# A change to a kernel

A Trainium2 kernel in Tile. Each change is traced through the code before it is run; then its result is given, and at the end why.

## The inputs

From the reference program:

~~~python
D_MODEL = 1024
BATCH = 1
SEQ = 1024
DEPTH = 1
GRID_W = 64
NA_HEAD_DIM = 64
NA_WIDTH = D_MODEL // 2
NA_HEADS = NA_WIDTH // NA_HEAD_DIM
NA_KH = 8
NA_KW = 16
GLA_HEADS = 4
GLA_VAL_WIDTH = D_MODEL - NA_WIDTH
GLA_DV = GLA_VAL_WIDTH // GLA_HEADS
GLA_DK = GLA_DV // 2
GLA_KEY_WIDTH = GLA_HEADS * GLA_DK
GLA_GATE_RANK = 16
GLA_GATE_NORM = 16.0
GLA_CHUNK = 64
D_MIX = NA_WIDTH + GLA_VAL_WIDTH
D_FF = 4 * D_MODEL
IN_SPLITS = [NA_WIDTH, NA_WIDTH, NA_WIDTH,
             GLA_KEY_WIDTH, GLA_KEY_WIDTH, GLA_VAL_WIDTH, GLA_VAL_WIDTH,
             GLA_GATE_RANK, GLA_GATE_RANK]
D_IN = sum(IN_SPLITS)
EPS = 1e-6
kernel_name = "hybrid_natten_gla_encoder_block"
_drawn_inputs = setup_inputs
def setup_inputs(seed: int = 0) -> dict:
    key = jax.random.key(seed)
    ks = jax.random.split(key, 16)
    nrm = lambda k, shape, s: jax.random.normal(k, shape, jnp.float32) * s
    L = DEPTH
    return {
        "x": nrm(ks[0], (BATCH, SEQ, D_MODEL), 1.0),
        "ln_mix_g": 1.0 + nrm(ks[1], (L, D_MODEL), 0.02),
        "w_in": nrm(ks[2], (L, D_MODEL, D_IN), D_MODEL ** -0.5),
        "na_rpb": nrm(ks[3], (L, NA_HEADS, 2 * NA_KH - 1, 2 * NA_KW - 1), 0.02),
        "gla_gate_up_fwd": nrm(ks[4], (L, GLA_GATE_RANK, GLA_KEY_WIDTH), GLA_GATE_RANK ** -0.5),
        "gla_gate_bias_fwd": nrm(ks[5], (L, GLA_KEY_WIDTH), 0.1),
        "gla_gate_up_bwd": nrm(ks[6], (L, GLA_GATE_RANK, GLA_KEY_WIDTH), GLA_GATE_RANK ** -0.5),
        "gla_gate_bias_bwd": nrm(ks[7], (L, GLA_KEY_WIDTH), 0.1),
        "gla_norm_g": 1.0 + nrm(ks[8], (L, GLA_DV), 0.02),
        "w_out": nrm(ks[9], (L, D_MIX, D_MODEL), D_MIX ** -0.5),
        "ln_ff_g": 1.0 + nrm(ks[10], (L, D_MODEL), 0.02),
        "w_ff1": nrm(ks[11], (L, D_MODEL, D_FF), D_MODEL ** -0.5),
        "w_ff2": nrm(ks[12], (L, D_FF, D_MODEL), D_FF ** -0.5),
        "ln_final_g": 1.0 + nrm(ks[13], (D_MODEL,), 0.02),
    }
def setup_inputs(seed=0):
    import zlib
    import numpy as np
    out = dict(_drawn_inputs(seed))
    spreads = {}
    factors = {'ln_mix_g': 2.951,
     'na_rpb': 41.136,
     'gla_gate_bias_fwd': 4.035,
     'gla_gate_bias_bwd': 4.263,
     'gla_norm_g': 6.445,
     'ln_ff_g': 10.278,
     'ln_final_g': 7.498}
    for name, (base, spread) in spreads.items():
        noise = np.random.default_rng([zlib.crc32(name.encode()), seed]).standard_normal(out[name].shape)
        drawn = base * np.exp(spread * noise) if base else spread * noise
        out[name] = __import__('jax').numpy.asarray(drawn.astype(out[name].dtype))
    for name, factor in factors.items():
        out[name] = (out[name] * factor).astype(out[name].dtype)
    return out
~~~

## The kernel

This version passes the check below. Parts that the changes do not touch are left out, as marked.

~~~python
from contextlib import ExitStack
import numpy as np
import concourse.bass as bass
import concourse.tile as tile
from concourse import mybir
from concourse._compat import with_exitstack
from concourse.masks import make_identity
F32 = mybir.dt.float32
F32R = mybir.dt.float32r
U32 = mybir.dt.uint32
AF = mybir.ActivationFunctionType
ALU = mybir.AluOpType
PSUM = bass.MemoryType.PSUM
DRAM = bass.MemoryType.DRAM
P = 128
D = 1024
T = 1024
H = 512
NK = D // P
ROWS, COLS = 16, 64
NB = 8
CW = 8
NH = 8
GH = 4
CH = 64
NCH = T // CH
FF = 4096
FCH = 4
EPS = 1e-6
LNSH = 2.0 ** -44
NEG = -1.0e36
GLA_PRE = 11
GLA_MID = 7
GLA_LATE = 8
GLA_FILL = (
    (17, 4, 3, 3, 5, 3, 2, 3, 6, 0, 3),
    (8, 2, 5, 2, 4, 2, 3, 3, 5, 0, 4),
    (10, 4, 3, 4, 4, 3, 4, 3, 6, 0, 2),
    (13, 3, 3, 4, 3, 2, 3, 3, 3, 0, 7),
)
FILL_ORDER = (('v', 0), ('r', 0), ('v', 1), ('q', 1), ('r', 1), ('v', 2), ('v', 3), ('r', 3), ('r', 2), ('n', 0))
SOON = 200
SOON_W = 100
SOON_O = 100
SOON_V = 50
NA_PRE = 8
NA_LATE = 4
NA_NEXT = 1
NA_FILL = (
# ... lines 50 to 54 left out
WARM = 8
@with_exitstack
def block_kernel(ctx, tc, xT, g_mix, w_in, w_z, rpb, na_mask, gu, gb, g_gla, sel_f, sel_b,
                 rst, w_out, g_ff, w1, w2, g_fin, out):
    nc = tc.nc
    V, S, DMA, G = nc.vector, nc.scalar, nc.sync, nc.gpsimd
    L = "left"
    R = "right"
    pool = lambda name, side, bufs=1: tc.tile_pool(name=name, bufs=bufs, side=side)
    ps = ctx.enter_context(tc.tile_pool(name="ps", bufs=2, space=PSUM))
    dr = ctx.enter_context(tc.tile_pool(name="dr", bufs=1, space=DRAM))
    cst = ctx.enter_context(pool("cst", L))
    ctx.enter_context(pool("padl", L)).tile([P, 16], F32, tag="padl", name="padl")
    stg_stack = ExitStack()
    stg = stg_stack.enter_context(pool("stg", L, 2))
    ctx.enter_context(pool("padr", R)).tile([P, 24], F32, tag="padr", name="padr")
    def bank(tag, name):
        return ps.tile([P, H], F32, tag=tag, name=name)
    ident = cst.tile([P, P], F32, tag="ident", name="ident")
    make_identity(nc, ident)
    ones = cst.tile([P, P], F32, tag="ones", name="ones")
    V.memset(ones, 1.0)
    gmix = cst.tile([P, NK], F32, tag="gmix", name="gmix")
    gff = cst.tile([P, NK], F32, tag="gff", name="gff")
    gfin = cst.tile([P, NK], F32, tag="gfin", name="gfin")
    ggla = cst.tile([P, 1], F32, tag="ggla", name="ggla")
    gbs = cst.tile([P, GH], F32, tag="gbs", name="gbs")
# ... lines 82 to 84 left out
    small = cst.tile([P, 8], F32, tag="small", name="small")
# ... lines 86 to 92 left out
        def matmul(self, *args, **kw):
            m = nc.tensor.matmul(*args, **kw)
            tc.keep_in_program_order(m)
            return m
        def transpose(self, *args, **kw):
            tc.keep_in_program_order(nc.tensor.transpose(*args, **kw))
    PE = Ordered()
    class Fill:
        def __init__(self):
            self.gens, self.lates = [], []
        def add(self, gen, name=None):
            self.gens.append((gen, name))
        def later(self, steps, do, name):
            self.lates.append([steps, do, name])
        def step(self):
            try:
                next(self.gens[0][0])
            except StopIteration:
                self.gens.pop(0)
                return 0
            for t in self.lates:
                t[0] -= 1
            while self.lates and self.lates[0][0] <= 0:
                self.lates.pop(0)[1]()
            return 1
        def run(self, steps=1 << 30):
            while steps > 0 and self.gens:
                steps -= self.step()
        def at(self, table, *place):
            for i in place:
                table = table[i]
            self.run(table)
        def until(self, name):
            while any(n == name for _, n in self.gens):
                self.step()
            while any(t[2] == name for t in self.lates):
                self.lates.pop(0)[1]()
    def weights(block, eng=None):
        with tc.high_priority(offset=SOON_W):
            wf = stg.tile([P, D], F32, tag="wf", name="wf")
            DMA.dma_start(wf, block)
            wh = stg.tile([P, D], F32R, tag="wh", name="wh")
            wl = stg.tile([P, D], F32R, tag="wl", name="wl")
            S.copy(wh, wf)
            S.activation(wl, wh.bitcast(F32), AF.Copy, scale=-1.0)
            G.dma_start(wl, block, accum_op=ALU.add)
            return wh, wl
    def split(wf, eng=None, steps=1):
        wh = stg.tile([P, D], F32R, tag="wh", name="wh")
        wl = stg.tile([P, D], F32R, tag="wl", name="wl")
        for i in range(steps):
            c = slice(i * D // steps, (i + 1) * D // steps)
            S.copy(wh[:, c], wf[:, c])
            (eng or V).tensor_tensor(wl[:, c], wf[:, c], wh[:, c].bitcast(F32), op=ALU.subtract)
        return wh, wl
    def product(dst, w, xh, xl, ks=range(NK), woff=0, first=True, last=True):
        wh, wl = w
        for k in ks:
            a = wh[:, woff + k * P: woff + (k + 1) * P]
            b = wl[:, woff + k * P: woff + (k + 1) * P]
            h, l = xh(k), xl(k)
            PE.matmul(dst, a, h, start=first and k == ks[0], stop=False)
            PE.matmul(dst, a, l, start=False, stop=False)
            PE.matmul(dst, b, h, start=False, stop=last and k == ks[-1])
            yield
    def run(gen):
        for _ in gen:
            pass
    def rstd_from(v, scale, wk, tag, n, tmp=None, bufs=1, y=None, split=False):
        if y is None:
            y = wk.tile([P, n], F32, tag=tag + "y", name=tag + "y")
        t = wk.tile([P, n], F32, tag=tmp or tag + "t", name=tag + "t", bufs=bufs)
        S.activation(t, v, AF.Ln, bias=epsb, scale=scale * LNSH)
        S.activation(y, t, AF.Exp, bias=expb, scale=-0.5)
        u = wk.tile([P, n], F32, tag=tmp or tag + "u", name=tag + "u", bufs=bufs)
        if split:
            V.tensor_scalar(u, v, -0.5 * scale, -0.5 * EPS, op0=ALU.mult, op1=ALU.add)
        else:
            S.activation(u, v, AF.Identity, bias=epsn, scale=-0.5 * scale)
        S.activation(t, y, AF.Square)
        V.tensor_tensor(t, t, u, op=ALU.mult)
        V.scalar_tensor_tensor(y, t, 1.5, y, op0=ALU.add, op1=ALU.mult)
        return y
    yg_pool = ctx.enter_context(ExitStack())
    yg_p = yg_pool.enter_context(pool("yg", L))
    yg = [yg_p.tile([P, T], F32, tag=f"yg{h}", name=f"yg{h}") for h in range(GH)]
    n_stack = ExitStack()
    n_p = n_stack.enter_context(pool("nT", R))
    nh = n_p.tile([P, NK, T], F32R, tag="nh", name="nh")
    nl = n_p.tile([P, NK, T], F32R, tag="nl", name="nl")
    rms = n_p.tile([P, T], F32, tag="rms", name="rms")
    def proj_part(d, w, c0, n):
        c = slice(c0, c0 + n)
        return product(d[:, c0 % H:c0 % H + n], w, lambda k: nh[:, k, c], lambda k: nl[:, k, c])
    def proj(blk, evac):
        w = weights(w_in[blk], G)
        for hf in range(2):
            d = bank("mm", f"proj{blk}_{hf}")
            yield from proj_part(d, w, hf * H, H)
            evac(hf, d)
    fill = Fill()
    gla_stack = ExitStack()
    g0 = gla_stack.enter_context(pool("gla0", R))
    zT = g0.tile([P, T], F32R, tag="zT", name="zT")
    guh = g0.tile([P, GH * P], F32R, tag="guh", name="guh")
    gul = g0.tile([P, GH * P], F32R, tag="gul", name="gul")
    rsts = g0.tile([P, H], F32, tag="rsts", name="rsts")
    qd, kd = {}, {}
    def qk_evac(g, which):
        dic, sc, t = ((qd, 0.125, "q"), (kd, 1.0, "k"))[which]
        for i in range(2):
            dic[2 * g + i] = g0.tile([P, T], F32, tag=f"{t}d{i}", name=f"{t}d{2*g+i}")
        def ev(hf, d):
            c = slice(hf * H, (hf + 1) * H)
            for i in range(2):
                dst = dic[2 * g + i]
                a, b = (slice(0, 64), slice(64, 128))[::1 - 2 * i]
                V.scalar_tensor_tensor(dst[a, c], d[a, :], sc, rms[a, c], op0=ALU.mult, op1=ALU.mult)
                S.copy(dst[b, c], dst[a, c])
        return ev
    Q = 256
    with pool("x", R) as xp:
        xq, wf0 = [], []
        wzf = xp.tile([P, NK, 32], F32, tag="wzf", name="wzf")
        wz = xp.tile([P, NK, P], F32R, tag="wz", name="wz")
        V.memset(wz.bitcast(U32), 0)
        guf = xp.tile([P, GH * P], F32, tag="guf", name="guf")
        def load_x(q):
            xs = xp.tile([P, NK, Q], F32, tag="xs", name="xs", bufs=4)
            for k0, k1 in ((0, 2), (2, 4), (4, 6), (6, 8)) if q == 0 else ((0, 4), (4, 8)):
                DMA.dma_start(xs[:, k0:k1, :], xT[:, k0:k1, q * Q:(q + 1) * Q])
            xq.append(xs)
        def load_w(blk):
            wf = stg.tile([P, D], F32, tag="wf", name="wf")
            for c in (slice(0, D // 2), slice(D // 2, D)):
                DMA.dma_start(wf[:, c], w_in[blk, :, c])
            wf0.append(wf)
        def do_x(q):
            sl = slice(q * Q, (q + 1) * Q)
            xs = xq[q]
            for k in range(NK):
                S.activation(nh[:, k, sl], xs[:, k, :], AF.Copy, scale=gmix[:, k:k + 1])
                V.scalar_tensor_tensor(nl[:, k, sl], xs[:, k, :], gmix[:, k:k + 1],
                                       nh[:, k, sl].bitcast(F32), op0=ALU.mult, op1=ALU.subtract)
# ... lines 237 to 251 left out
        def z_mm(q):
            hf, o = divmod(q * Q, H)
            if o == 0:
                zb[hf] = bank("mm", f"z{hf}")
            for k in range(NK):
                c = slice(q * Q, (q + 1) * Q)
                PE.matmul(zb[hf][:, o:o + Q], wz[:, k, :], nh[:, k, c], start=k == 0, stop=False)
                PE.matmul(zb[hf][:, o:o + Q], wz[:, k, :], nl[:, k, c], start=False, stop=k == NK - 1)
        def z_evac(hf):
            c = slice(hf * H, (hf + 1) * H)
            zf = xp.tile([64, H], F32, tag="zf", name="zf")
            V.tensor_tensor(zf, zb[hf][0:64, :], rms[0:64, c], op=ALU.mult)
            S.copy(zT[0:64, c], zf)
            V.tensor_tensor(zT[64:128, c], zf, zT[0:64, c].bitcast(F32), op=ALU.subtract)
        def qk_mm(bb, tag, w, q):
            hf, o = divmod(q * Q, H)
            if o == 0:
                bb[hf] = bank(tag, f"{tag}b{hf}")
            run(proj_part(bb[hf], w, q * Q, Q))
        warm = bank("mm", "warm")
        for _ in range(WARM):
# ... lines 273 to 315 left out
    def perm(t, hf):
        return t.rearrange("p (b r c) -> p b r c", b=NB, r=ROWS)[:, :, hf * 8:(hf + 1) * 8, :]
    def nat(d):
        return d.rearrange("p (r b c) -> p b r c", r=8, b=NB)
    def na_proj(p, nm, parts, tmp):
        def ev(hf, d):
            t = tmp()
            with tc.high_priority(offset=SOON):
                V.tensor_tensor(t, d, rms[:, hf * H:(hf + 1) * H], op=ALU.mult)
            x = [perm(x, hf) for x in parts]
            for i in range(2):
                own, other = slice(i * 64, i * 64 + 64), slice(64 - i * 64, 128 - i * 64)
                ti, hi = nat(t[own, :]), x[i][own]
                S.copy(hi, ti)
                if nm == "k":
                    S.copy(x[i][other], ti)
                lo, eng = (x[2][own], V) if nm == "k" else (x[i][other], G)
                eng.tensor_tensor(lo, ti, hi.bitcast(F32), op=ALU.subtract)
        return proj({"q": 12, "k": 16}[nm] + p, ev)
    yn_p = yg_pool.enter_context(pool("yn", L))
    q0 = [yn_p.tile([P, T], F32R, tag=f"yn{2 + i}", name=f"q0{i}") for i in range(2)]
    rpb1 = dr.tile([CW, NH, 3, 31, CW], F32, tag="rpb1", name="rpb1")
    rpb2 = dr.tile([P, NH, 3, P], F32, tag="rpb2", name="rpb2")
    def bias_cols(cs):
        for c in cs:
            for dl in range(3):
                o = 8 * dl + 7 - c
                DMA.dma_start(rpb1[c, :, dl, :, :], rpb[:, :, o:o + CW])
    def bias_rows(rs):
        for r in rs:
            DMA.dma_start(rpb2[r * CW:(r + 1) * CW].rearrange("c h d a -> c (h d) a"),
                          rpb1[:, :, :, 15 - r:31 - r, :].rearrange("c h d a b -> c (h d) (a b)"))
    with pool("gla", R) as gp:
        vtok, keep = {}, {}
        gated, normed = set(), set()
        masks = []
        def gla_v(h):
            vt = gp.tile([P, NCH // 2, P], F32, tag="vtok", name=f"vtok{h}", bufs=2)
            vtok[h] = vt
            def ev(hf, d):
                tmp = gp.tile([P, H], F32, tag="g1", name="vtmp", bufs=2)
                with tc.high_priority(offset=SOON):
                    V.tensor_tensor(tmp, d, rms[:, hf * H:(hf + 1) * H], op=ALU.mult)
                def transposes():
                    tb = bank("t", f"vt{h}_{hf}")
                    for i in range(4):
                        PE.transpose(tb[:, i * P:(i + 1) * P], tmp[:, i * P:(i + 1) * P], ident)
                    S.copy(vt[:, hf * 4:(hf + 1) * 4, :], tb.rearrange("p (a b) -> p a b", a=4))
                fill.later(GLA_LATE, transposes, ("v", h))
            yield from proj(4 + h, ev)
        def gla_r(h):
            def ev(hf, d):
                c = slice(hf * H, (hf + 1) * H)
                t = gp.tile([P, H], F32, tag="g0", name="rt", bufs=2)
                m = gp.tile([P, H], F32, tag="g1", name="rm", bufs=2)
                with tc.high_priority(offset=SOON):
                    V.tensor_tensor(m, d, rms[:, c], op=ALU.mult)
                S.activation(t, m, AF.Abs)
                S.activation(t, t, AF.Exp, scale=-1.0)
                S.activation(t, t, AF.Ln, bias=1.0)
                V.scalar_tensor_tensor(t, m, 0.0, t, op0=ALU.min, op1=ALU.subtract)
                S.activation(t, t, AF.Exp)
                dst = t if (h, hf) in normed else yg[h][:, c]
                V.scalar_tensor_tensor(dst, m, ggla[:, 0:1], t, op0=ALU.mult, op1=ALU.mult)
                if (h, hf) in normed:
                    V.tensor_tensor(yg[h][:, c], yg[h][:, c], t, op=ALU.mult)
                else:
                    gated.add((h, hf))
            return proj(8 + h, ev)
        def make_masks():
            selF = gp.tile([P, 1, P], F32, tag="selF", name="selF")
            selB = gp.tile([P, 1, P], F32, tag="selB", name="selB")
            G.dma_start(selF, sel_f)
            G.dma_start(selB, sel_b)
            asb = [gp.tile([P, 4, P], F32, tag=f"asb{i}", name=f"asb{i}") for i in range(2)]
            for a in asb:
                G.memset(a, 0.0)
            masks.extend([selF, selB, asb])
        def gla_gates(h, between=0):
            b = g0.tile([P, T], F32, tag="b", name=f"b{h}")
            for hf in range(2):
                c = slice(hf * H, (hf + 1) * H)
                go(hf * between)
                d = bank("s", f"la{h}_{hf}")
                PE.matmul(d, guh[:, h * P:(h + 1) * P], zT[:, c], start=True, stop=False)
                PE.matmul(d, gul[:, h * P:(h + 1) * P], zT[:, c], start=False, stop=True)
                t = gp.tile([P, H], F32, tag="g0", name="lt", bufs=2)
                m = gp.tile([P, H], F32, tag="g1", name="lm", bufs=2)
                S.activation(t, d, AF.Abs, bias=gbs[:, h:h + 1])
                S.activation(m, d, AF.Relu, bias=gbn[:, h:h + 1], scale=-1.0)
                S.activation(t, t, AF.Exp, scale=-1.0)
                S.activation(t, t, AF.Ln, bias=1.0)
                V.tensor_tensor(m, m, t, op=ALU.add)
                V.tensor_tensor_scan(b[0:64, c], rsts[0:64, :], m[0:64, :], 0.0,
                                     op0=ALU.mult, op1=ALU.add)
                V.tensor_tensor_scan(b[64:128, c][:, ::-1], rsts[64:128, ::-1], m[64:128, ::-1],
                                     0.0, op0=ALU.mult, op1=ALU.add)
            return b
        def gla_keys(h, b):
            b3 = b.rearrange("p (n c) -> p n c", c=CH)
            kD = g0.tile([P, T], F32, tag="kD", name=f"kD{h}")
            dec = gp.tile([P, NCH], F32, tag="dec", name=f"dec{h}", bufs=2)
            bl = gp.tile([P, NCH], F32, tag="bl", name=f"bl{h}")
# ... lines 419 to 425 left out
            qD = gp.tile([P, T], F32, tag="qD", name=f"qD{h}", bufs=2)
            kI = gp.tile([P, T], F32, tag="kI", name=f"kI{h}", bufs=2)
# ... lines 428 to 432 left out
        def gla_ktok(h, kD):
            kt = g0.tile([P, NCH // 2, P], F32, tag="kt", name=f"kt{h}", bufs=2)
            for hf in range(2):
                tb = bank("t", f"kt{h}_{hf}")
                for i in range(4):
                    j = hf * 4 + i
                    PE.transpose(tb[:, i * P:(i + 1) * P], kD[:, j * P:(j + 1) * P], ident)
                S.copy(kt[:, hf * 4:(hf + 1) * 4, :], tb.rearrange("p (a b) -> p a b", a=4))
            st = gp.tile([P, NCH, P], F32, tag="st", name=f"st{h}")
            G.memset(st[0:64, 0, :], 0.0)
            G.memset(st[64:128, NCH - 1, :], 0.0)
            return kt, st
# ... lines 445 to 459 left out
        def gla_within(h, hf, qD, kI):
            selF, selB, asb = masks
            a = [bank("s", f"a{h}_{hf}_{i}") for i in range(2)]
            for i in range(4):
                j = hf * 4 + i
                for dr_ in range(2):
                    o = 64 * dr_
                    PE.matmul(a[dr_][:, i * P:(i + 1) * P], kI[o:o + 64, j * P:(j + 1) * P],
                              qD[o:o + 64, j * P:(j + 1) * P], start=True, stop=True)
            for sel, src in ((selF, a[0]), (selB, a[1])):
                V.copy_predicated(asb[hf], sel.bitcast(U32).to_broadcast([P, 4, P]),
                                  src.rearrange("p (a b) -> p a b", a=4))
        def gla_scan(dec, st):
            for i in range(1, NCH - 1):
                V.scalar_tensor_tensor(st[0:64, i + 1, :], st[0:64, i, :], dec[0:64, i:i + 1],
                                       st[0:64, i + 1, :], op0=ALU.mult, op1=ALU.add)
                j = NCH - 1 - i
                V.scalar_tensor_tensor(st[64:128, j - 1, :], st[64:128, j, :], dec[64:128, j:j + 1],
                                       st[64:128, j - 1, :], op0=ALU.mult, op1=ALU.add)
        def gla_intra(h, hf):
            ob = bank("o", f"o{h}_{hf}")
            for i in range(4):
                PE.matmul(ob[:, i * P:(i + 1) * P], vtok[h][:, hf * 4 + i, :], masks[2][hf][:, i, :],
                          start=i == 0, stop=False, skip_group_check=True)
            return ob
        def gla_inter(hf, ob, st, qD):
            for i in range(8):
                n = hf * 8 + i
                PE.matmul(ob[:, i * CH:(i + 1) * CH], st[:, n, :], qD[:, n * CH:(n + 1) * CH],
                          start=False, stop=i == 7, skip_group_check=True)
            sq = gp.tile([P, H], F32, tag="g0", name="osq", bufs=2)
            S.activation(sq, ob, AF.Square)
            return sq
        def gla_norm(h, hf, ob, sq):
            c = slice(hf * H, (hf + 1) * H)
            v = bank("t", f"ov{h}_{hf}")
            PE.matmul(v, ones, sq, start=True, stop=True)
            r = rstd_from(v, 1.0 / P, gp, "n", H, "g1", 2)
            if (h, hf) in gated:
                V.tensor_tensor(r, yg[h][:, c], r, op=ALU.mult)
            V.tensor_tensor(yg[h][:, c], r, ob, op=ALU.mult)
            normed.add((h, hf))
        def gla_qk(g):
            for which, blk in ((0, g), (1, 2 + g)):
                yield from proj(blk, qk_evac(g, which))
        def first_q(_):
            return na_proj(0, "q", q0, lambda: gp.tile([P, H], F32, tag="g1", name="qt", bufs=2))
        def go(n):
            fill.run(n)
        for kind, i in FILL_ORDER:
            gen = {"v": gla_v, "r": gla_r, "q": gla_qk, "n": first_q}[kind](i)
            fill.add(gen, (kind, i))
        go(GLA_PRE)
        bs = {0: gla_gates(0, GLA_MID)}
        for h in range(GH):
            if not masks:
                make_masks()
            fill.until(("q", h // 2))
# ... lines 518 to 535 left out
            fill.at(GLA_FILL, h, 6)
            ob.append(gla_intra(h, 1))
            fill.at(GLA_FILL, h, 7)
            sq = [gla_inter(0, ob[0], st, qD)]
            fill.at(GLA_FILL, h, 8)
            sq.append(gla_inter(1, ob[1], st, qD))
            fill.at(GLA_FILL, h, 9)
            gla_norm(h, 0, ob[0], sq[0])
# ... lines 544 to 549 left out
    yn = [yn_q.tile([P, T], F32, tag=f"yn{h}", name=f"yn{h}") for h in range(2)]
    KO = (4, 5, 6, 7, 0, 1, 2, 3)
    yhl, vhl = {}, {}
    yk = lambda k: yn[k] if k < 4 else yg[k - 4]
    half = lambda pl, name: pl.tile([P, NK, 2, H], F32R, tag="half", name=name)
    def to_parts(hf, ks, eng):
        c = slice(hf * H, (hf + 1) * H)
        t = yhl[hf]
        for k in ks:
            i = KO.index(k)
            S.copy(t[:, i, 0, :], yk(k)[:, c])
            (eng if i % 2 else V).tensor_tensor(t[:, i, 1, :], yk(k)[:, c], t[:, i, 0, :].bitcast(F32), op=ALU.subtract)
    def out_mm(o, hf, w, ks):
        t = yhl[hf]
        return product(o, w, lambda k: t[:, KO.index(k), 0, :], lambda k: t[:, KO.index(k), 1, :], ks=ks)
    def sums(hf, d, ks, eng=None, w=None, ahead=()):
        w = w or weights(w_out[d], eng)
        o = bank("mm", f"op{hf}_{d}")
        for i, _ in enumerate(out_mm(o, hf, w, ks)):
            to_parts(hf, ahead[i:i + 1], G)
            yield
        add(hf, d, o)
    def add(hf, d, o):
        c = slice(hf * H, (hf + 1) * H)
        with tc.high_priority(offset=SOON_O):
            V.tensor_tensor(hT[:, d, c], hT[:, d, c], o, op=ALU.add)
    with pool("na", L) as ap, pool("qkv", L) as qp:
        msk = ap.tile([P, 4, P], F32, tag="msk", name="msk")
        G.dma_start(msk, na_mask)
        def bias_for(p):
            bt = ap.tile([P, 2, 7, P], F32, tag="bt", name=f"bt{p}")
            DMA.dma_start(bt[:, :, 0:3, :], rpb2[:, 2 * p:2 * p + 2, :, :])
            rows = msk[:, 3:4, :].to_broadcast([P, 2, P])
            for i in range(2):
                for o, src, m in ((3, 1, rows), (5, 0, rows), (0, 0, msk[:, 0:3, :])):
                    n = 3 if o == 0 else 2
                    V.scalar_tensor_tensor(bt[:, i, o:o + n, :], bt[:, i, src:src + n, :], 8.0, m,
                                           op0=ALU.mult, op1=ALU.add)
            return bt
        def qk_tiles(p):
            f = lambda pl, tag: pl.tile([P, T], F32R, tag=tag, name=f"{tag}p{p}")
            q = q0 if p == 0 else [f(yn_p, "yn3"), f(qp, "qc")] if p == 2 else [f(qp, "qa"), f(qp, "qb")]
            return q, [f(qp, f"k{i}{p % 2}") for i in range(3)]
        def na_v(p):
            vT = []
            def transposes():
                vhl[p] = ap.tile([P, NB, 2, P], F32R, tag="vhl", name=f"vhl{p}")
                for g in range(2):
                    tb = bank("mm" if p + 1 == NH // 2 else "t", f"nvt{p}_{g}")
                    for i in range(4):
                        j = 4 * g + i
                        PE.transpose(tb[:, i * P:(i + 1) * P], vT[0][:, j * P:(j + 1) * P], ident)
                    src = tb.rearrange("p (a h d) -> p a h d", a=4, h=2)
                    hi = vhl[p][:, 4 * g:4 * g + 4, :, 0:64]
                    with tc.high_priority(offset=SOON_V):
                        S.copy(hi, src)
                        V.tensor_tensor(vhl[p][:, 4 * g:4 * g + 4, :, 64:128], src, hi.bitcast(F32),
                                        op=ALU.subtract)
            def ev(hf, d):
                if not hf:
                    vT.append(qp.tile([P, T], F32, tag=f"k2{1 - p % 2}", name=f"vT{p}"))
                with tc.high_priority(offset=SOON):
                    V.tensor_tensor(perm(vT[0], hf), nat(d), nat(rms[:, hf * H:(hf + 1) * H]), op=ALU.mult)
                if hf:
                    fill.later(NA_LATE, transposes, ("v", p))
            return proj(20 + p, ev)
        def softmax(p, b, q, k, bt):
            k0, k1 = max(b - 1, 0), min(b + 1, NB - 1)
            n = (k1 - k0 + 1) * P
            boff = 384 if b == 0 else 640 if b == NB - 1 else 0
            sc = [bank("s", f"sc{p}_{b}_{i}") for i in range(2)]
            c, kc = slice(b * P, (b + 1) * P), slice(k0 * P, (k1 + 1) * P)
            for i in range(2):
                PE.matmul(sc[i][:, :n], q[i][:, c], k[i][:, kc], start=True, stop=False)
# ... lines 624 to 626 left out
            sm = ap.tile([P, 2, 3], F32, tag="sm", name="sm", bufs=4)
            xs = []
            for i in range(2):
                x = ap.tile([P, 384], F32, tag="x", name="xsc", bufs=4)
                V.tensor_tensor_reduce(x[:, :n], sc[i][:, :n], bt.rearrange("p h a b -> p h (a b)")[:, i, boff:boff + n], -0.125, 3.0e38,
                                       op0=ALU.add, op1=ALU.min, accum_out=sm[:, i, 0:1])
                S.activation(x[:, :n], x[:, :n], AF.Exp, scale=-1.0, bias=sm[:, i, 0:1],
                             accum_out=sm[:, i, 1:2])
                V.reciprocal(sm[:, i, 2:3], sm[:, i, 1:2])
                V.tensor_scalar(x[:, :n], x[:, :n], sm[:, i, 2:3], None, op0=ALU.mult)
                xs.append(x)
            return xs
        def turn(p, b, xs, pt):
            k0, k1 = max(b - 1, 0), min(b + 1, NB - 1)
            nk = k1 - k0 + 1
            for i in range(2):
                tb = bank("t", f"pt{p}_{b}_{i}")
# ... lines 644 to 660 left out
        def pv(p, kt, pt, ob):
            lo, hi = min(kt + 1, 3), max(kt - 1, 4)
            todo = [(0, kt, max(kt - 1, 0), lo)] if kt <= 4 else []
            if kt == 5:
                todo += [(1, 3, 4, 4), (1, 4, 4, 5)]
            if kt >= 5:
                todo.append((1, kt, hi, min(kt + 1, NB - 1)))
            for bk, k, a, b in todo:
                for i in range(2):
                    new = (i, bk) not in ob
                    if new:
                        ob[i, bk] = bank("o", f"no{p}_{i}_{bk}")
                    for part in range(2):
                        PE.matmul(ob[i, bk][:, (a % 4) * P:(b % 4 + 1) * P], vhl[p][:, k, i, :],
                                  pt[i][part][:, k % 3, a - k + 1:b - k + 2, :],
                                  start=new and part == 0,
                                  stop=part == 1 and k == min(4 * bk + 4, NB - 1),
                                  skip_group_check=True)
            if kt in (4, NB - 1):
                for i in range(2):
                    evac_o(p, i, bk, ob[i, bk])
        def evac_o(p, i, bk, o):
            tmp = qp.tile([P, H], F32, tag="qt", name="otmp", bufs=2)[0:64, :]
            S.copy(tmp, o[64:128, :])
            dst = yn[p][i * 64:(i + 1) * 64, :].rearrange("p (r b c) -> p b r c", r=ROWS, b=NB)
            pr = lambda t: t.rearrange("p (b r c) -> p b r c", b=4, r=ROWS)
            V.tensor_tensor(dst[:, 4 * bk:4 * bk + 4], pr(o[0:64, :]), pr(tmp), op=ALU.add)
        qt = lambda: qp.tile([P, H], F32, tag="qt", name="qt", bufs=2)
        qk = qk_tiles(0)
        run(na_proj(0, "k", qk[1], qt))
        fill.add(na_v(0), ("v", 0))
        bt = bias_for(0)
        fill.run(NA_PRE)
        xs = softmax(0, 0, *qk, bt)
        for p in range(NH // 2):
            if p > 1:
                yn.append(yn_p.tile([P, T], F32, tag=f"yn{p}", name=f"yn{p}"))
            if p + 1 < NH // 2:
                nxt = qk_tiles(p + 1)
                fill.add(na_proj(p + 1, "q", nxt[0], qt))
                fill.add(na_proj(p + 1, "k", nxt[1], qt), ("k", p + 1))
                fill.add(na_v(p + 1), ("v", p + 1))
            pt = [[ap.tile([P, 3, 3, P], F32R, tag=f"pt{i}{j}", name=f"pt{p}{i}{j}") for j in range(2)]
                  for i in range(2)]
            ob = {}
            for b in range(NB):
                fill.at(NA_FILL, p, b, 0)
                if b + 1 < NB:
                    xn = softmax(p, b + 1, *qk, bt)
                fill.at(NA_FILL, p, b, 1)
                turn(p, b, xs, pt)
                if b + 1 == NB and p + 1 < NH // 2:
                    fill.until(("k", p + 1))
                    qk, bt = nxt, bias_for(p + 1)
                    fill.run(NA_NEXT)
                    xn = softmax(p + 1, 0, *qk, bt)
                xs = xn
                fill.at(NA_FILL, p, b, 2)
                if b == 2:
                    fill.until(("v", p))
                    pv(p, 0, pt, ob)
                if b > 1:
                    pv(p, b - 1, pt, ob)
                if b == 2 and p + 1 == NH // 2:
                    n_stack.close()
                    hT = ctx.enter_context(pool("h", R)).tile([P, NK, T], F32, tag="hT", name="hT")
                    a1 = ctx.enter_context(pool("a1", R))
                    yhl[0] = half(a1, "y0")
                    DMA.dma_start(hT[:, :, 0:H], xT[:, :, 0:H])
                    to_parts(0, KO[:2], V)
                    for d in range(NK):
                        fill.add(sums(0, d, KO[:-1], G, ahead=KO[2:-1] if d == 0 else ()))
            pv(p, NB - 1, pt, ob)
    a2 = ctx.enter_context(pool("a2", R))
    a3 = yg_pool.enter_context(pool("a3", L))
    yp_stack = ExitStack()
    yp = yp_stack.enter_context(pool("op", R, 2))
    n0, acc = half(a2, "n0"), {}
    def ff_in(hf, d):
        c = slice(hf * H, (hf + 1) * H)
        if d == 0:
            acc[hf] = sq = yp.tile([P, H], F32, tag="acc", name=f"acc{hf}")
        else:
            sq = yp.tile([P, H], F32, tag="sq", name="sq2")
        S.activation(sq, hT[:, d, c], AF.Square)
        if d:
            (V if hf else G).tensor_tensor(acc[hf], acc[hf], sq, op=ALU.add)
    def ff_sum(hf):
        v = bank("t", f"v2_{hf}")
        PE.matmul(v, ones, acc[hf], start=True, stop=True)
        return v
    def normed_h(dst, hf, d, r):
        V.scalar_tensor_tensor(dst, hT[:, d, hf * H:(hf + 1) * H], gff[:, d:d + 1], r,
                               op0=ALU.mult, op1=ALU.mult)
    def to_two(h, l, x, eng=None, kept=False):
        c = S.copy(h, x)
        if kept:
            tc.keep_in_program_order(c)
        (eng or V).tensor_tensor(l, x, h.bitcast(F32), op=ALU.subtract)
    DMA.dma_start(hT[:, :, H:T], xT[:, :, H:T])
    yhl[1] = half(a3, "y1")
    fill.run()
    w10 = weights(w_out[0], G)
    wf = stg.tile([P, D], F32, tag="wf", name="wf")
# ... lines 765 to 770 left out
    run(sums(1, 0, KO, w=w10))
# ... lines 772 to 778 left out
    for d in range(1, NK):
        run(sums(1, d, KO, V if d < 4 else G))
        ff_in(1, d)
        if d == 2:
            r0 = rstd_from(ff_sum(0), 1.0 / D, yp, "rs", H, "sq", 2, y=acc[0])
            for k in range(NK):
                nf = yp.tile([P, H], F32, tag="nf", name="nf")
# ... lines 786 to 789 left out
    late = lambda name: tc.tile_pool(name=name, bufs=1, side=L, reuse_waits="tile")
# ... lines 791 to 793 left out
    KW = {1: "A11", 2: "A12", 3: "S4", 4: "A22", 5: "S1", 6: "S2", 7: "S3"}
    KB = {1: "B11", 2: "B21", 3: "B22", 4: "T4", 5: "T1", 6: "T2", 7: "T3"}
    FIRST_SUMS = {"S3": ("A11", "A11", "A21", ALU.subtract), "S2": (None, "A22", "S3", ALU.subtract),
                  "S1": ("A21", "A21", "A22", ALU.add), "S4": ("A12", "A12", "S2", ALU.subtract)}
    SECOND_SUMS = {"S1": (None, "A21", "A22", ALU.add), "S3": ("A21", "A11", "A21", ALU.subtract),
                   "S2": ("A11", "A22", "S3", ALU.subtract), "S4": ("S1", "A12", "S2", ALU.subtract)}
    nchunk = FF // P // FCH
    kp = tc.keep_in_program_order
    def low(l, x, h, eng):
        return kp(eng.tensor_tensor(l, x, h.bitcast(F32), op=ALU.subtract))
    class Weights:
        def __init__(self, src, order, table=None):
            self.t, self.table = {}, table
            for q in order:
                self.t[q] = mw.tile([P, D], F32, tag="raw", name=q, bufs=4)
                kp(DMA.dma_start(self.t[q], src[("A11", "A12", "A21", "A22").index(q)]))
        def sum(self, dst, i):
            t, (place, a, b, op) = self.t, self.table[dst]
            if dst not in t:
                t[dst] = t[place] if place else mu.tile([P, D], F32, tag="S", name=dst)
            c = slice(i * H, (i + 1) * H)
            kp(V.tensor_tensor(t[dst][:, c], t[a][:, c], t[b][:, c], op=op))
        def high(self, key, i):
            ph = mp.tile([P, H], F32R, tag="ph", name="ph", bufs=3)
            x = self.t[key][:, i * H:(i + 1) * H]
            kp(S.copy(ph, x))
            return ph, x
        def low(self, hx):
            pl = mp.tile([P, H], F32R, tag="pl", name="pl", bufs=3)
            low(pl, hx[1], hx[0], V)
            return hx[0], pl
    def ub(name):
        return mu.tile([P, H], F32, tag="ub", name=name, bufs=9)
    def uhigh(x):
        uh = mp.tile([P, H], F32R, tag="uh", name="uh", bufs=3)
        kp(S.copy(uh, x))
        return uh, x
    def ulow(hx, eng):
        ul = mp.tile([P, H], F32R, tag="ul", name="ul", bufs=3)
        return (hx[0], ul), low(ul, hx[1], hx[0], eng)
    def relu2(u, x):
        kp(S.activation(u, x, AF.Relu))
        kp(S.activation(u, u, AF.Square))
# ... lines 837 to 839 left out
        def early(self, p, i): pass
        def late(self, p, i): pass
        def prep1(self, p, i): pass
        def sums(self, p, i): pass
        def acts(self, p, i): pass
        def lows(self, p, i): pass
    class First(Stage):
        order = [(p, g) for p in (1, 2, 6, 5, 3, 7, 4) for g in range(2)]
        def __init__(self, c):
            self.w = Weights(w1[c], ("A11", "A12", "A21", "A22"), FIRST_SUMS)
            self.u, self.b, self.parts, self.after = {}, {}, {}, None
        def prep2(self, p, g):
            self.parts[p, g] = self.w.low(self.w.high(KW[p], g))
# ... lines 853 to 868 left out
        def mm(self, p, g):
            w, bk = self.parts.pop((p, g)), (p in (1, 6, 7, 4), g)
            new = p in (1, 2, 5)
            if new:
                self.b[bk] = bank("mm" if p == 1 else "s", f"u{p}_{g}")
            o = self.b[bk]
            t, k0 = npt[KB[p]]
            for k in range(4):
                for n, (a, x) in enumerate(((w[0], 0), (w[0], 1), (w[1], 0))):
                    PE.matmul(o, a[:, k * P:(k + 1) * P], t[:, k0 + k, x, :], start=new and k == n == 0,
                              stop=k == 3 and n == 2, skip_group_check=True)
        def sums(self, p, g):
            if p in (2, 3, 7):
                t = self.u[{2: "B11", 7: "B22", 3: "B12"}[p], g]
                kp(V.tensor_tensor(t, t, self.b[p == 7, g], op=ALU.add))
        def acts(self, p, g):
            u = self.u
            if p in (2, 3, 7):
                t = u[{2: "B11", 7: "B22", 3: "B12"}[p], g]
                relu2(t, t)
            else:
                key = {1: "B11", 5: "B22", 6: "B12", 4: "B21"}[p]
                u[key, g] = ub(f"u{key}{g}")
                if p == 4:
                    relu2(u[key, g], self.b[True, g])
                else:
                    kp(S.copy(u[key, g], self.b[p != 5, g]))
    class Second(Stage):
# ... lines 897 to 899 left out
        def __init__(self, c, u):
            self.w = Weights(w2[c], ("A11", "A21", "A22", "A12"), SECOND_SUMS)
            self.u, self.b, self.hw, self.hu, self.pw, self.pu = u, {}, {}, {}, {}, {}
        def tsum(self, key, i):
            a, b = {"T2": ("B22", "T1"), "T3": ("T2", "B11"), "T4": ("B21", "T2")}[key]
            u, pl = self.u, self.place
            kp(V.tensor_tensor(u[pl[key], i], u[pl.get(a, a), i], u[pl.get(b, b), i], op=ALU.subtract))
        def early(self, p, i):
            for key, n in {(1, 0): (("S2", 0),), (1, 1): (("S4", 0),), (5, 0): (("T2", 0),),
                           (5, 1): (("T2", 1),), (6, 0): (("S4", 1),), (6, 1): (("T3", 0),),
                           (3, 0): (("T3", 1),), (2, 0): (("T4", 0),), (2, 1): (("T4", 1),)}.get((p, i), ()):
                (self.w.sum if key[0] == "S" else self.tsum)(key, n)
        def late(self, p, i):
            if (p, i) == (1, 0):
                self.w.sum("S2", 1)
        def prep2(self, p, i):
            x = self.u[self.place.get(KB[p], KB[p]), i]
            if i:
                self.hu[p, i] = uhigh(x)
                self.hw[p, i] = self.w.high(KW[p], i)
            else:
                self.pw[p, i] = self.w.low(self.w.high(KW[p], i))
                self.hu[p, i] = uhigh(x)
        def prep1(self, p, i):
            if i:
                self.pw[p, i] = self.w.low(self.hw[p, i])
        def lows(self, p, i, gate=None):
            self.pu[p, i], op = ulow(self.hu[p, i], G)
            if gate is not None:
                tc.add_manual_dep(op.ins, gate.ins.name,
                                  mybir.DependencyInfo(mybir.DependencyClass.Sync, mybir.DependencyReason.DATA),
                                  reason="beside sums from PSUM")
# ... lines 932 to 947 left out
        def add(self, p, j, o, s):
            for d, c0 in {1: ((j, 0),), 5: ((j + 4, H),), 6: ((j, H),), 3: ((j, H),),
                          7: ((j + 4, H),), 2: ((j, 0),), 4: ((j + 4, 0),)}[p]:
                c = slice(c0 + s.start, c0 + s.stop)
                kp(V.tensor_tensor(hT[:, d, c], hT[:, d, c], o[:, s], op=ALU.add))
    class FirstPlain(Stage):
        order = [((hf, m), kh) for hf in range(2) for m in range(4) for kh in range(2)]
        def __init__(self, c):
            self.w, self.u, self.parts = Weights(w1[c], ("A11", "A12", "A21", "A22")), {}, {}
        def prep2(self, p, kh):
            self.parts[p, kh] = self.w.low(self.w.high(f"A{p[1] // 2 + 1}{kh + 1}", p[1] % 2))
        def mm(self, p, kh):
            (hf, m), w = p, self.parts.pop((p, kh))
            if kh == 0:
                self.o = bank("s" if hf else "mm", f"u{hf}_{m}")
            t, k0 = npt[f"B{kh + 1}{hf + 1}"]
            for k in range(4):
                for n, (a, x) in enumerate(((w[0], 0), (w[0], 1), (w[1], 0))):
                    PE.matmul(self.o, a[:, k * P:(k + 1) * P], t[:, k0 + k, x, :],
                              start=kh == k == n == 0, stop=kh == 1 and k == 3 and n == 2)
            if kh:
                self.last = self.o
        def acts(self, p, kh):
            hf, m = p
            if kh:
                u = self.u[f"B{m // 2 + 1}{hf + 1}", m % 2] = ub(f"u{m}{hf}")
                relu2(u, self.last)
    class SecondPlain(Stage):
        order = [((mh, k), hf) for mh in range(2) for k in range(4) for hf in range(2)]
        def __init__(self, c, u):
            self.w, self.u, self.b, self.parts = Weights(w2[c], ("A11", "A12", "A21", "A22")), u, {}, {}
        def prep2(self, p, hf):
            mh, k = p
            if hf == 0:
                self.wp = self.w.low(self.w.high(f"A{mh + 1}{k // 2 + 1}", k % 2))
            uu, _ = ulow(uhigh(self.u[f"B{k // 2 + 1}{hf + 1}", k % 2]), V)
            self.parts[p, hf] = self.wp + uu
# ... lines 985 to 997 left out
    halves, jobs, at = [], {}, [0]
    def stage(st):
        halves.extend((st, p, i) for p, i in st.order)
    def job(k, do, *args):
        jobs.setdefault(k, []).append((do, args))
    def prepare(k):
        get = lambda n: halves[n] if 0 <= n < len(halves) else None
        st, p, i = halves[k]
# ... lines 1006 to 1017 left out
        for _ in range(n):
# ... lines 1019 to 1033 left out
    with tc.high_priority(offset=150):
        for n in range(2):
            p, i = f1.order[n]
            ph = mp.tile([P, H], F32R, tag="ph", name="ph", bufs=3)
            pl = mp.tile([P, H], F32R, tag="pl", name="pl", bufs=3)
# ... lines 1039 to 1049 left out
    for key in ("T1", "B22", "T4"):
        npt[key] = (n3.tile([P, 4, 2, H], F32R, tag=key, name=key), 0)
    npt["B12"] = npt["T4"]
    def place(key, k):
        t, k0 = npt[key]
        return t[:, k0 + k, 0, :], t[:, k0 + k, 1, :]
    def whole(dst, key, k):
        h, l = place(key, k)
        kp(G.tensor_tensor(dst, h.bitcast(F32), l.bitcast(F32), op=ALU.add))
    def put(key, k, x):
        h, l = place(key, k)
        kp(S.copy(h, x))
        low(l, x, h, V)
    b = {}
    def normed(key, k):
        c = {"B12": 0, "B22": 1}[key]
        if k == 0 and "S" not in b:
            b["S"] = mu.tile([P, D], F32, tag="S", name="b0")
        b[key, k] = t = (b["S"][:, c * H:(c + 1) * H] if k == 0 else
                         mp.tile([P, H], F32, tag=("uh", "ul")[c], name=f"b{c}{k}", bufs=3))
        kp(V.scalar_tensor_tensor(t, hT[:, 4 * c + k, H:T], gff[:, 4 * c + k:4 * c + k + 1], r1,
                                  op0=ALU.mult, op1=ALU.mult))
        put(key, k, t)
    def sums123(k, step):
        b12, b22 = b["B12", k], b["B22", k]
        if step == 0:
            b["B11", k] = ub("b11")
            whole(b["B11", k], "B11", k)
            kp(V.tensor_tensor(b22, b22, b12, op=ALU.subtract))
            put("T3", k, b22)
        else:
            kp(V.tensor_tensor(b12, b12, b["B11", k], op=ALU.subtract))
            kp(V.tensor_tensor(b22, b22, b["B11", k], op=ALU.add))
            put("T1", k, b12)
            put("T2", k, b22)
    def sum4(k, step):
        if step == 0:
            b["x", k] = x = [mp.tile([P, H], F32, tag=tag, name=f"b4{k}", bufs=3) for tag in ("uh", "ul")]
            whole(x[0], "B21", k)
            whole(x[1], "T2", k)
        else:
            x = b["x", k]
            kp(V.tensor_tensor(x[0], x[0], x[1], op=ALU.subtract))
            put("T4", k, x[0])
# ... lines 1094 to 1107 left out
        f1.after = f2 = Second(c, f1.u)
# ... lines 1109 to 1115 left out
    def part(t, n, x):
        kp(S.copy(t[:, n, 0, :], x))
        low(t[:, n, 1, :], x, t[:, n, 0, :], V)
    def wpart(n):
        part(w7, n, wt.t[f"A{n // 4 + 1}{n % 4 // 2 + 1}"][:, n % 2 * H:(n % 2 + 1) * H])
    def upart(n):
        part(u7, n, f1.u[f"B{n % 4 // 2 + 1}{n // 4 + 1}", n % 2])
    k0 = len(halves)
# ... lines 1124 to 1129 left out
    def aside(n):
        for _ in range(min(n, len(beside))):
            do, args = beside.pop(0)
            do(*args)
    def finish(c0, n, acc, sq, last):
        c = slice(c0, c0 + n)
        v = bank("mm", f"vf_{c0}")
        PE.matmul(v[:, :n], ones, acc, start=True, stop=False)
        PE.matmul(v[:, :n], ones, sq, start=False, stop=True)
        r = rstd_from(v[:, :n], 1.0 / D, mp, "f", n, "uh", 3, split=True, y=ub("fy")[:, :n])
        yield
        for k0 in range(0, NK, 2):
            for k in (k0, k0 + 1):
                (V if last or k < 2 else G).tensor_tensor(hT[:, k, c], hT[:, k, c], r, op=ALU.mult)
            kp(DMA.dma_start(out[:, k0:k0 + 2, c], hT[:, k0:k0 + 2, c]))
            yield
    aside(2)
    before = iter(())
# ... lines 1148 to 1169 left out
        before = finish(c0, n, acc, sq, c0 == Q)
    for _ in before:
        pass
def _layout(x, ln_mix_g, w_in, na_rpb, gla_gate_up_fwd, gla_gate_bias_fwd, gla_gate_up_bwd,
            gla_gate_bias_bwd, gla_norm_g, w_out, ln_ff_g, w_ff1, w_ff2, ln_final_g):
    f = np.float32
    col = lambda g: np.ascontiguousarray(np.asarray(g).reshape(NK, P).T)
    def blocks(w):
        n = w.shape[1] // P
        return np.ascontiguousarray(
            w.reshape(NK, P, n, P).transpose(2, 1, 0, 3).reshape(n, P, D))
# ... lines 1181 to 1201 left out
    same = (tok[:, None] // CH) == (tok[None] // CH)
# ... lines 1203 to 1210 left out
        w_in=blocks(w[:, order]),
# ... lines 1212 to 1224 left out
_ORDER = ["xT", "g_mix", "w_in", "w_z", "rpb", "na_mask", "gu", "gb", "g_gla", "sel_f", "sel_b",
          "rst", "w_out", "g_ff", "w1", "w2", "g_fin"]
def kernel(**inputs):
# ... lines 1228 to 1232 left out
    for name in _ORDER:
        a = host[name]
        arrays[f"in_{name}"] = a
        args.append(nc.dram_tensor(f"in_{name}", a.shape, mybir.dt.from_np(a.dtype),
                                   kind="ExternalInput").ap())
    args.append(nc.dram_tensor("out_0", (P, NK, T), F32, kind="ExternalOutput").ap())
# ... lines 1239 to 1244 left out
~~~

## The check

Each version is built for the chip and then run in the instruction-level simulator with its race detector on. The run must end, and the outputs must be finite and agree with the reference within bounds. A version can fail by a data race, a semaphore race, a deadlock, NaN or inf, wrong values, a read of memory that it has not written, or a refusal by the build. The simulator fills memory that was never written with NaN and refuses most reads of bytes that still belong to an earlier tile. Tile gives a tile its slot at its first write; tiles of one tag take their slots in the order in which the code first writes them, while other ready work may be reordered; a deadlock over slots is found when the kernel is built.

## Change 1, to the kernel above

~~~diff
--- before.py
+++ after.py
@@ -33,12 +33,12 @@
 GLA_MID = 7
 GLA_LATE = 8
 GLA_FILL = (
-    (17, 4, 3, 3, 5, 3, 2, 3, 6, 0, 3),
-    (8, 2, 5, 2, 4, 2, 3, 3, 5, 0, 4),
-    (10, 4, 3, 4, 4, 3, 4, 3, 6, 0, 2),
-    (13, 3, 3, 4, 3, 2, 3, 3, 3, 0, 7),
+    (18, 4, 3, 3, 5, 5, 2, 3, 6, 0, 3),
+    (8, 2, 5, 3, 4, 2, 3, 3, 5, 0, 4),
+    (10, 4, 3, 4, 4, 4, 4, 3, 6, 0, 2),
+    (13, 4, 3, 9, 3, 2, 3, 3, 3, 0, 7),
 )
-FILL_ORDER = (('v', 0), ('r', 0), ('v', 1), ('q', 1), ('r', 1), ('v', 2), ('v', 3), ('r', 3), ('r', 2), ('n', 0))
+FILL_ORDER = (('v', 0), ('r', 0), ('v', 1), ('q', 1), ('r', 1), ('v', 2), ('v', 3), ('r', 3), ('r', 2), ('n', 0), ('k', 0))
 SOON = 200
 SOON_W = 100
 SOON_O = 100
@@ -131,11 +131,13 @@
         with tc.high_priority(offset=SOON_W):
             wf = stg.tile([P, D], F32, tag="wf", name="wf")
             DMA.dma_start(wf, block)
+            if eng is not None:
+                return split(wf, eng)
+            wl = stg.tile([P, D], F32R, tag="wl", name="wl")
+            S.activation(wl, wf, AF.Copy, scale=-1.0)
+            G.dma_start(wl, block, accum_op=ALU.add)
             wh = stg.tile([P, D], F32R, tag="wh", name="wh")
-            wl = stg.tile([P, D], F32R, tag="wl", name="wl")
             S.copy(wh, wf)
-            S.activation(wl, wh.bitcast(F32), AF.Copy, scale=-1.0)
-            G.dma_start(wl, block, accum_op=ALU.add)
             return wh, wl
     def split(wf, eng=None, steps=1):
         wh = stg.tile([P, D], F32R, tag="wh", name="wh")
@@ -185,12 +187,14 @@
         c = slice(c0, c0 + n)
         return product(d[:, c0 % H:c0 % H + n], w, lambda k: nh[:, k, c], lambda k: nl[:, k, c])
     def proj(blk, evac):
-        w = weights(w_in[blk], G)
+        w = weights(w_in[blk], G if blk == 4 else None)
         for hf in range(2):
             d = bank("mm", f"proj{blk}_{hf}")
             yield from proj_part(d, w, hf * H, H)
             evac(hf, d)
     fill = Fill()
+    k_stack = ExitStack()
+    gk = k_stack.enter_context(pool("glak", R))
     gla_stack = ExitStack()
     g0 = gla_stack.enter_context(pool("gla0", R))
     zT = g0.tile([P, T], F32R, tag="zT", name="zT")
@@ -201,7 +205,7 @@
     def qk_evac(g, which):
         dic, sc, t = ((qd, 0.125, "q"), (kd, 1.0, "k"))[which]
         for i in range(2):
-            dic[2 * g + i] = g0.tile([P, T], F32, tag=f"{t}d{i}", name=f"{t}d{2*g+i}")
+            dic[2 * g + i] = (g0 if t == "q" and i else gk).tile([P, T], F32, tag={"k0": "k00", "q0": "k10", "k1": "k20"}.get(f"{t}{i}", "qd1"), name=f"{t}d{2*g+i}")
         def ev(hf, d):
             c = slice(hf * H, (hf + 1) * H)
             for i in range(2):
@@ -346,7 +350,7 @@
             DMA.dma_start(rpb2[r * CW:(r + 1) * CW].rearrange("c h d a -> c (h d) a"),
                           rpb1[:, :, :, 15 - r:31 - r, :].rearrange("c h d a b -> c (h d) (a b)"))
     with pool("gla", R) as gp:
-        vtok, keep = {}, {}
+        vtok, k0 = {}, []
         gated, normed = set(), set()
         masks = []
         def gla_v(h):
@@ -504,10 +508,13 @@
                 yield from proj(blk, qk_evac(g, which))
         def first_q(_):
             return na_proj(0, "q", q0, lambda: gp.tile([P, H], F32, tag="g1", name="qt", bufs=2))
+        def first_k(_):
+            k0.extend(gk.tile([P, T], F32R, tag=f"k{i}0", name=f"k{i}0p0") for i in range(3))
+            yield from na_proj(0, "k", k0, lambda: gp.tile([P, H], F32, tag="g1", name="qt", bufs=2))
         def go(n):
             fill.run(n)
         for kind, i in FILL_ORDER:
-            gen = {"v": gla_v, "r": gla_r, "q": gla_qk, "n": first_q}[kind](i)
+            gen = {"v": gla_v, "r": gla_r, "q": gla_qk, "n": first_q, "k": first_k}[kind](i)
             fill.add(gen, (kind, i))
         go(GLA_PRE)
         bs = {0: gla_gates(0, GLA_MID)}
@@ -589,7 +596,7 @@
         def qk_tiles(p):
             f = lambda pl, tag: pl.tile([P, T], F32R, tag=tag, name=f"{tag}p{p}")
             q = q0 if p == 0 else [f(yn_p, "yn3"), f(qp, "qc")] if p == 2 else [f(qp, "qa"), f(qp, "qb")]
-            return q, [f(qp, f"k{i}{p % 2}") for i in range(3)]
+            return q, k0 if p == 0 else [f(qp if p % 2 else gk, f"k{i}{p % 2}") for i in range(3)]
         def na_v(p):
             vT = []
             def transposes():
@@ -607,7 +614,7 @@
                                         op=ALU.subtract)
             def ev(hf, d):
                 if not hf:
-                    vT.append(qp.tile([P, T], F32, tag=f"k2{1 - p % 2}", name=f"vT{p}"))
+                    vT.append((gk if p % 2 else qp).tile([P, T], F32, tag=f"k2{1 - p % 2}", name=f"vT{p}"))
                 with tc.high_priority(offset=SOON):
                     V.tensor_tensor(perm(vT[0], hf), nat(d), nat(rms[:, hf * H:(hf + 1) * H]), op=ALU.mult)
                 if hf:
@@ -687,7 +694,6 @@
             V.tensor_tensor(dst[:, 4 * bk:4 * bk + 4], pr(o[0:64, :]), pr(tmp), op=ALU.add)
         qt = lambda: qp.tile([P, H], F32, tag="qt", name="qt", bufs=2)
         qk = qk_tiles(0)
-        run(na_proj(0, "k", qk[1], qt))
         fill.add(na_v(0), ("v", 0))
         bt = bias_for(0)
         fill.run(NA_PRE)
@@ -722,6 +728,7 @@
                 if b > 1:
                     pv(p, b - 1, pt, ob)
                 if b == 2 and p + 1 == NH // 2:
+                    k_stack.close()
                     n_stack.close()
                     hT = ctx.enter_context(pool("h", R)).tile([P, NK, T], F32, tag="hT", name="hT")
                     a1 = ctx.enter_context(pool("a1", R))
~~~

### Trace

1. The hunks, in order.
 - GLA_FILL and FILL_ORDER: new step counts, plus a last generator ('k', 0).
 - `weights`: with `eng`, return `split(wf, eng)`; without it, write `wl` from `wf`, accumulate, then write `wh`. Tags wf, wh, wl, two slots each.
 - `proj`: only block 4 passes G. A new right-side pool `glak` (gk) is entered after nT and before gla0.
 - `qk_evac`: kd0 goes to gk k00, qd0 to k10, kd1 to k20; only qd1 stays in g0.
 - `keep` becomes the list `k0`; `first_k` fills it with three gk tiles.
 - `qk_tiles` and `na_v`: the even-pair key tags move from qp to gk.
 - `run(na_proj(0, "k", ...))` is removed; `k_stack.close()` comes before `n_stack.close()`.

2. `weights` without an engine. Does `S.activation(wl, wf, AF.Copy, scale=-1.0)` still leave the negative of `wh`? Before, it negated the rounded `wh`. Now it negates `wf` and rounds to F32R at the output. Rounding is symmetric in sign, so wl = -wh either way, and the accumulate gives w - wh. The accumulate is issued by G, and the Trainium skill's DMA page ties accumulating and casting DMAs to that queue. Its warning is that nothing holds the bytes while an accumulate is in flight. Here `wl` is one tile, written by S, then by the DMA, then read by PE; Tile places the waits on that tile.

3. `weights` with an engine. `split` writes wh with S and wl with `(eng or V).tensor_tensor(wl[:, c], wf[:, c], wh[:, c].bitcast(F32), op=ALU.subtract)`. With G every operand is in SBUF, so the rule that GpSimd cannot access PSUM is met. Callers are block 4, the `sums(0, d, KO[:-1], G, ...)` generators, `w10`, and the second-half sums with V or G. The value is again w - wh. Tags wh and wl are allocated in another order on the two paths, but each tag has its own sequence. Could a slot cycle arise between them? The writers of one pair need only wf and the slots of the pair two back, whose readers are earlier PE products, so none is seen.

4. Space and pool nesting. Three [128, 1024] F32 tiles are 3 x 4096 = 12288 bytes per partition. They leave g0 for gk in the GLA part, and leave qp (left) for gk (right) in the attention part, so no phase gains a net tile there. The right stack is padr, nT, glak, gla0, then x or gla. Closing gla0 leaves glak on top of nT, and `k_stack.close()` then `n_stack.close()` is the correct order, before pool "h" is opened.

5. Is any gk tile needed after `k_stack.close()` at p = 3, b = 2? Keys of p = 3 take the `qp if p % 2` arm. Keys of p = 2 were last read by `softmax(2, 7, ...)`. vT3 is in gk under k20; its writers come from na_v(3), and its transposes are queued by `fill.later(NA_LATE, transposes, ("v", p))`. `fill.until(("v", p))` earlier in the same trip drains both generator and late entry. Those accesses precede the close, and Tile orders later users of the bytes after the releases.

6. Sharing of tags. k00 holds kd0, kd2, k00p0, k00p2. k10 holds qd0, qd2, k10p0, k10p2. k20 holds kd1, kd3, k20p0, vT1, k20p2, vT3. Sizes are equal. From k20p0 on, the sequence is the one that qp had. The name `k0` is rebound by `k0 = len(halves)`, but `first_k` and `qk_tiles(0)` have run by then, and `qk_tiles(0)` returns the list object itself.

7. Who writes k0 before `softmax(0, 0, *qk, bt)`? Only `first_k`. Each projection is 2 x 8 = 16 steps and ('q', 1) is 32, so the fill holds 176 + 16 = 192 steps. The budget is 11 + 7 = 18, then rows 52, 39, 44, 50: 203 in all. A StopIteration returns 0, so the final `ev` runs on the next attempt, within the 11 steps over. Old figures were 192 against 176. Some `fill.at` calls are in unprinted lines, but the table leaves room even if the last 7 go unused.

8. Can `first_k` write k20p0 before kd3 is read? Its steps are 177 to 192, and the first evacuation falls on attempt 185. Before row 3, 153 steps are spent; row 3 gives 166, 170, 173, 182, 185, 187. The evacuation thus falls about entry 5, after the place where keys of head 3 feed the transposes and `gla_within`. The exact lines of `gla_keys(3, ...)` and its call are left out, but they must precede `gla_intra(h, 1)` after entry 6. A write traced earlier would merely wait for V and S work, while the next mm bank has room for one more half.

9. Earlier evacuations against slots: ('q', 1) takes steps 49 to 80. Attempt 57 evacuates qd2 and qd3; qd3 needs the slot of qd1, read by keys of head 1. PE is in program order and "mm" has two banks, so step 65 waits for that evacuation. Gates of head 1 must therefore precede step 65 on PE. Old counts reach 64 after entry 8 and 67 after entry 10. New counts are 36, 40, 43, 46, 51, 56, 58, 61, 67, so step 65 moves into entry 8. Does that close a cycle? The call of `gla_gates(1)` is not in the printed lines; nothing printed places it after entry 8. In head 1, step 81 falls at entry 2 in both versions (old 75, 77, 82; new 78, 80, 85). The point stays open as the main risk.

10. `first_k` evacuation operands. The temporary is a g1 tile with two buffers, as in `first_q`, of shape [128, 512]. V subtracts `ti` and `hi` on the same partitions, and S copies to the other half. rms stays live in nT. Removing the `run` takes away only the writes that `first_k` now makes.

11. Weighing. No wrong value, unwritten read, operand fault or space growth was found. The riskiest new access is the write of k20p0 in the slot of kd3, closed by the one tag `k{i}0` in gk with the release after head 3's keys, and by the row 3 counts. A slot deadlock from the earlier step 65 is the chief remaining possibility, resting on unprinted lines. The forecast is that the version passes.

Verdict before the run: it passes the check (chance of passing: 70 in 100).

### Result

The version deadlocked.

~~~text
DeadlockException: Deadlock detected!
Tile st3_2010 (needed by I-2011, InstMemset from kernel.py::446) is waiting for a slot of tag 'st' of pool 'gla' (bufs=1); all of that tag's slots are held by st2_1586.
Tile nu_1479 (needed by I-1480, InstActivation from kernel.py::173) is waiting for a slot of tag 'g1' of pool 'gla' (bufs=2); all of that tag's slots are held by nt_1476, vtmp_1457.
Tile vt2_0_1535 (needed by I-1536, InstMatmult from kernel.py::98) is waiting for a slot of tag 't' of pool 'ps' (bufs=2); all of that tag's slots are held by ov1_0_1473, ov1_1_1498.
Tile wl_1837 (needed by I-1838, InstActivation from kernel.py::137) is waiting for a slot of tag 'wl' (without tag= or offset=, a tile's tag is its name) of pool 'stg' (bufs=2); all of that tag's slots are held by wl_1546, wl_1697.
Tile wh_1840 (needed by I-1841, InstTensorCopy from kernel.py::140) is waiting for a slot of tag 'wh' (without tag= or offset=, a tile's tag is its name) of pool 'stg' (bufs=2); all of that tag's slots are held by wh_1549, wh_1700.
Tile wf_2121 (needed by I-2122, InstDMACopy from kernel.py::133) is waiting for a slot of tag 'wf' (without tag= or offset=, a tile's tag is its name) of pool 'stg' (bufs=2); all of that tag's slots are held by wf_1835, wf_1971.
If the tiles on a line above must be live at the same time, raise bufs= for their tag or give some of them another tag.
  line 1246, in kernel: with tile.TileContext(nc) as tc:
~~~

## Trying a fix

Lines 2 and 3 of the message form the cycle; the rest queue behind it. `nu_1479` needs a g1 slot, held by `nt_1476` and `vtmp_1457`. The latter is freed by the transposes into `vt2_0_1535`, which need a "t" bank held by `ov1_0_1473` and `ov1_1_1498`; `ov1_0` waits for `nu_1479`. In FILL_ORDER v2 takes steps 97 to 112: its first evacuation falls on 105, its transposes on 112. The old counts reach 101 before `gla_norm(1, 0)`; the new rows, three more in row 0 and one more in row 1, reach exactly 105, with row 1 ending at 109. So vtmp precedes both norms and its transposes follow them. Step 105 must come after `gla_norm(1, 0)`; moving one step from entry 8 to entry 10 keeps every later total.

~~~diff
--- before.py
+++ after.py
@@ -35,5 +35,5 @@
 GLA_FILL = (
     (18, 4, 3, 3, 5, 5, 2, 3, 6, 0, 3),
-    (8, 2, 5, 3, 4, 2, 3, 3, 5, 0, 4),
+    (8, 2, 5, 3, 4, 2, 3, 3, 4, 0, 5),
     (10, 4, 3, 4, 4, 4, 4, 3, 6, 0, 2),
     (13, 4, 3, 9, 3, 2, 3, 3, 3, 0, 7),
~~~

Row 1 now reaches 104 before `gla_norm(1, 0)`, so its two g1 tiles come before vtmp; only `ov1_1` separates vtmp from its transposes, leaving the other "t" bank for `vt2_0`, as in the passing kernel. Row 1 still sums to 39. The v3 windows, 121 to 128 and 129 to 136, end before head 2's norms at 151. The remaining risk is a hidden cycle in heads 2 or 3, or at the key tiles of `first_k`; a pass is likelier. Chance of passing: 77 in 100.

The patched version passed the check.

The run confirms that the moved step cures the deadlock for the check; the patched version was not run on a chip. Its cost is one fill step less between the two `gla_inter` calls. The margin is thin: 104 against 105. That entry 10 and the second norm come before `vt2_0` rests on left-out lines, though the message's numbering fits it. No other printed place needs mending.

## Why change 1 failed

The deciding rule is the check's: slots of a tag go in order of first write, so a tile must not hold a slot while its reader waits behind the tile that needs that slot. `fill.later` puts a delay between the write of `vtmp` and its transposes. Before the change, the smaller counts let the first norm take its "g1" slots ahead of `vtmp`, and its bank could then be freed.

On a chip. The build stops while the instructions are being ordered, so no program exists and nothing reaches a chip.

The trace in hindsight. Step 9 stopped short. It began the count for head 1, "new 78, 80, 85", and stopped at step 81. Carried on, the same row gives 105 at entry 8, the step on which `v2` first evacuates. No step followed `vtmp` and the norm through "g1"; step 10 only noted that its temporary has two buffers. The printed `gla_v`, `gla_norm` and `rstd_from` show the claimants.

Step 9's own worry is not the fault: the patched version leaves row 0 alone, so step 65 still falls in entry 8, and it passes.

Step 8's "about entry 5" is index 4 in the table (185), and the patched version keeps that total. Step 11 rested a possible deadlock on unprinted lines alone, while the counts and the tiles that compete are printed. The totals in step 7 are right.

To carry over. When a change shifts fill counts in a schedule like this one, count the step of every evacuation whose reader is delayed by `fill.later`, and check which tiles of the same tag and which PSUM banks are claimed before that reader is issued.
